# A change to a kernel

A Trainium2 kernel in Tile. Each change is traced through the code before it is run; then its result is given, and at the end why.

## The inputs

From the reference program:

~~~python
D_MODEL = 1024
BATCH = 1
SEQ = 256
DEPTH = 1
HEAD_DIM = 64
N_HEADS_A = D_MODEL // (2 * HEAD_DIM)
N_HEADS_B = D_MODEL // (2 * HEAD_DIM)
WIDTH_A = N_HEADS_A * HEAD_DIM
WIDTH_B = N_HEADS_B * HEAD_DIM
MIX_WIDTH = WIDTH_A + WIDTH_B
N_IDX_HEADS = 8
IDX_DIM = 64
TOPK_MAX = 256
D_FF = 2816
N_BUCKETS = 32
MAX_DISTANCE = 128
SPARSE_BLOCK = 32
SB_BLOCK = 128
N_SUBLAYERS = 3
N_MOD = 3 * N_SUBLAYERS
EPS = 1e-6
IN_SIZES = [WIDTH_A, WIDTH_A, WIDTH_A, N_IDX_HEADS * IDX_DIM, IDX_DIM, N_IDX_HEADS,
            WIDTH_B, WIDTH_B, WIDTH_B]
IN_COLS = sum(IN_SIZES)
IN_SPLITS = list(np.cumsum(IN_SIZES)[:-1])
FOURIER_GROUPS = 4
FOURIER_WIDTH = D_MODEL // 2
FOURIER_GROUP_DIM = FOURIER_WIDTH // FOURIER_GROUPS
MLA_HEADS = 8
QK_NOPE_DIM = 64
QK_ROPE_DIM = 32
V_HEAD_DIM = (D_MODEL // 2) // MLA_HEADS
Q_LORA_RANK = 384
KV_LORA_RANK = 256
Q_BLOCK = 128
ROPE_THETA = 10000.0
NORM_EPS = 1e-6
N_ADA = 9
SPLIT_1 = FOURIER_WIDTH
SPLIT_2 = SPLIT_1 + Q_LORA_RANK
def setup_inputs(seed=0):
    out = dict(first_inputs(seed))
    for name, value in second_inputs(seed + 1).items():
        if name != "x":
            out[name + "_2"] = value
    return out
def setup_inputs(seed=0):
    import zlib
    import numpy as np
    out = dict(_drawn_inputs(seed))
    spreads = {}
    factors = {'g_out_a': 5.218,
     'g_out_b': 5.179,
     'ada_b_2': 4.914,
     'ffn1_norm_2': 8.0,
     'mix_norm_2': 8.0,
     'q_norm_2': 8.0,
     'w_q_up_2': 8.0,
     'kv_norm_2': 8.0,
     'w_kv_up_2': 3.713,
     'w_mla_out_2': 3.765,
     'ffn2_norm_2': 55.033,
     'final_norm_2': 8.753}
    for name, (base, spread) in spreads.items():
        noise = np.random.default_rng([zlib.crc32(name.encode()), seed]).standard_normal(out[name].shape)
        drawn = base * np.exp(spread * noise) if base else spread * noise
        out[name] = __import__('jax').numpy.asarray(drawn.astype(out[name].dtype))
    for name, factor in factors.items():
        out[name] = (out[name] * factor).astype(out[name].dtype)
    return out
~~~

## The kernel

This version passes the check below. Parts that the changes do not touch are left out, as marked.

~~~python
import math
from contextlib import ExitStack
import numpy as np
import concourse.bass as bass
import concourse.bass_isa as bass_isa
import concourse.tile as tile
from concourse import mybir
from concourse._compat import with_exitstack
F32 = mybir.dt.float32
F32R = mybir.dt.float32r
I32 = mybir.dt.int32
AF = mybir.ActivationFunctionType
OP = mybir.AluOpType
AX = mybir.AxisListType
D = 1024
S = 256
DFF = 2816
NB = DFF // 256
EPS = 1e-6
BIG = 1.0e30
LOW = -3.0e38
# ... lines 22 to 37 left out
        self.srcs, self.a, self.n = [(src, 0, 1024)], 2, 1024
        self.vec, self.k0 = vec, k0
        self.raw = None
        self.steps = 2
class Vec:
    def __init__(self, blk, col, kind, g=None, factor=1.0, first=False):
        self.blk, self.col, self.kind, self.g, self.factor, self.first = blk, col, kind, g, factor, first
        self.acc = None
        self.nxt = None
@with_exitstack
def body(ctx: ExitStack, tc: tile.TileContext, I, K, out, upto=99):
    nc = tc.nc
    PE, ACT, DVE, POOL = nc.tensor, nc.scalar, nc.vector, nc.gpsimd
    cnt = [0]
    def T(pool, shape, dt, tag):
        cnt[0] += 1
        return pool.tile(shape, dt, tag=tag, name=f"{tag}_{cnt[0]}")
    const = ctx.enter_context(tc.tile_pool(name="const", bufs=1))
    rawp = ctx.enter_context(tc.tile_pool(name="rawp", bufs=RAWS))
    wp = ctx.enter_context(tc.tile_pool(name="wp", bufs=PIECES))
    accp = ctx.enter_context(tc.tile_pool(name="accp", bufs=2))
    modp = ctx.enter_context(tc.tile_pool(name="modp", bufs=1))
    nrm = ctx.enter_context(tc.tile_pool(name="nrm", bufs=2))
    ps = ctx.enter_context(tc.tile_pool(name="ps", bufs=2, space=bass.MemoryType.PSUM))
    dram = ctx.enter_context(tc.tile_pool(name="dram", bufs=1, space=bass.MemoryType.DRAM))
    def bank(tag):
        cnt[0] += 1
        return ps.tile([128, 512], F32, tag=tag, name=f"{tag}_{cnt[0]}", bufs=4 if tag == "acc" else 2)
    ctx.enter_context(tc.manual_schedule())
    h = const.tile([128, 2, D], F32, name="h")
    nTh = const.tile([128, 2, 8, 128], F32R, name="nTh")
    nTl = const.tile([128, 2, 8, 128], F32R, name="nTl")
    ident = const.tile([128, 128], F32, name="ident")
# ... lines 71 to 77 left out
    def gu_chunks(key, b, g, u):
        cs = [Chunk([(rows(g, k0, 4, b * 256, 256), 0, 256), (rows(u, k0, 4, b * 256, 256), 256, 256)],
                    4, 512, 2, 2) for k0 in (0, 4)]
        W[key, "gu", b] = [p for c in cs for p in c.pieces]
        return cs
    def mat_chunks(key, ap, kt, c0, n, users, k00=0):
        step = max(1, 2048 // n)
        per = max(1, 1024 // n)
        cs = []
        for k0 in range(0, kt, step):
            a = min(step, kt - k0)
            cs.append(Chunk([(rows(ap, k00 + k0, a, c0, n), 0, n)], a, n, per, users))
        W[key] = [p for c in cs for p in c.pieces]
        return cs
    def ffn_chunks(key, g, u, d):
        dcs = [mat_chunks((key, "d", b), d[b * 256:(b + 1) * 256], 2, 0, 1024, 2) for b in range(NB)]
# ... lines 94 to 99 left out
    adb = (I["b_ada"], I["ada_b_2"])
# ... lines 101 to 103 left out
    vecs = {}
    for p in range(6):
        blk, i = divmod(p, 3)
# ... lines 107 to 110 left out
    phase_vecs = []
# ... lines 112 to 116 left out
        vecs[a].nxt = vecs[b]
# ... lines 118 to 131 left out
    phase_w.append(
# ... lines 133 to 138 left out
        + mat_chunks("wm", I["w_mla_out_2"], 4, 0, 1024, 2)
        + mat_chunks("wo2", I["w_out_2"], 8, 0, 1024, 2))
    phase_w.append(ffn_chunks("f3", I["ffn2_w_gate_2"], I["ffn2_w_up_2"], I["ffn2_w_down_2"]))
    def spread(ws, as_):
        out, done = [], 0
        for i, c in enumerate(ws):
            out.append(c)
            want = min(len(as_), (i + 1) * len(as_) * 16 // (15 * len(ws)))
            while done < want:
                out.append(as_[done])
                done += 1
        return out
    loads = ada_chunks(vecs["S", 0]) + ada_chunks(vecs["A", 0])
    for p in range(min(6, upto)):
        loads += spread(phase_w[p], [c for v in phase_vecs[p] for c in ada_chunks(vecs[v])])
    items = []
    hold = []
    for c in loads:
        steps = [(c, i) for i in range(c.steps)]
        if isinstance(c, AdaChunk) and not c.vec.first:
            items.append(steps[0])
            hold.append(steps[1])
        else:
            for s in steps:
                items.append(s)
                if hold:
                    items.append(hold.pop(0))
    items += hold
    st = {"load": 0, "item": 0, "live": 0, "raw": 0}
    def load_more():
        while st["load"] < len(loads) and st["raw"] < RAWS:
# ... lines 170 to 174 left out
            c.view = v
            c.todo = c.steps
            st["load"] += 1
            st["raw"] += 1
    def finished(c):
        c.todo -= 1
# ... lines 181 to 205 stand in the diff
            v, k = c.vec, c.k0 + i
            DVE.scalar_tensor_tensor(v.acc, c.view[:, i, :], cvec[:, v.blk, k:k + 1], v.acc,
                                     op0=OP.mult, op1=OP.add)
            if k == 4 and v.nxt is not None and v.nxt.acc is None:
                vec_init(v.nxt)
            if k == 7 and not v.first:
                vec_finish(v)
            r = 0
        else:
            p = c.pieces[i]
            sz = p.n * c.n
            src = c.view[:, p.lo:p.lo + p.n, :]
            hi = T(wp, [128, 1024], F32R, "wh")[:, :sz].rearrange("p (a n) -> p a n", n=c.n)
            lo = T(wp, [128, 1024], F32R, "wl")[:, :sz].rearrange("p (a n) -> p a n", n=c.n)
            ACT.activation(hi, src, AF.Copy)
            DVE.tensor_tensor(lo, src, hi.bitcast(F32), op=OP.subtract)
            p.h, p.l = hi, lo
            st["live"] += 1
            r = 1
        st["item"] += 1
        finished(c)
        return r
    def blocked():
        if st["item"] >= len(items):
            return True
        c, i = items[st["item"]]
        return not isinstance(c, AdaChunk) and st["live"] >= PIECES
# ... lines 233 to 238 stand in the diff
            step()
    def done(p):
        p.left -= 1
        if p.left == 0:
            st["live"] -= 1
    def mm3(o, ah, al, bh, bl, first, last):
        PE.matmul(o, ah, bh, start=first, stop=False)
        PE.matmul(o, al, bh, start=False, stop=False)
        PE.matmul(o, ah, bl, start=False, stop=last)
# ... lines 248 to 255 left out
    def rstd_of(ssum, add):
        v = T(nrm, [128, 1], F32, "ms")
        r = T(nrm, [128, 1], F32, "rs")
        DVE.tensor_scalar(v, ssum[:, 0:1], ssum[:, 1:2], add, op0=OP.add, op1=OP.add)
        POOL.tensor_tensor(r, v, mhalf, op=OP.pow)
        return r
    def squares(src, ssum, c, n=512):
        cnt[0] += 1
        junk = nrm.tile([128, 512], F32, tag="junk", name=f"junk_{cnt[0]}", bufs=1)
        ACT.activation(junk[:, :n], src, AF.Square, accum_out=ssum[:, c:c + 1])
    rst = {}
    def stats(t):
        ssum = T(nrm, [128, 2], F32, "ss")
# ... lines 269 to 271 left out
    def update(t, accs, post):
        G = mod["G"]
        if post:
            ssum = T(nrm, [128, 2], F32, "ss")
# ... lines 276 to 279 left out
        s2 = T(nrm, [128, 2], F32, "ss")
        for c in range(2):
            cs = slice(c * 512, (c + 1) * 512)
            u = T(nrm, [128, 512], F32, "u")
            if post:
                DVE.scalar_tensor_tensor(u, accs[c], r, G[:, cs], op0=OP.mult, op1=OP.mult)
            else:
                DVE.tensor_tensor(u, accs[c], G[:, cs], op=OP.mult)
            DVE.tensor_tensor(h[:, t, cs], h[:, t, cs], u, op=OP.add)
            squares(h[:, t, cs], s2, c)
        yield
        rst[t] = rstd_of(s2, 1024 * EPS)
# ... lines 292 to 306 stand in the diff
        DVE.tensor_tensor(lo, src, hi.bitcast(F32), op=OP.subtract)
    def ffn(key, post, opening):
        with tc.tile_pool(name=key, bufs=2) as fp:
            acc = {}
            gus, hts = {}, {}
            def gu(t, b, j0, j1, tk=True):
                if j0 == 0:
                    gus[t, b] = bank("gu")
                o = gus[t, b]
                for j in range(j0, j1):
                    p = W[key, "gu", b][j]
                    need(p)
                    for kk in range(2):
                        k = 2 * j + kk
                        mm3(o, nTh[:, t, k, :], nTl[:, t, k, :], p.h[:, kk, :], p.l[:, kk, :], k == 0, k == 7)
                    done(p)
                if j1 == 4:
# ... lines 324 to 326 left out
                    DVE.tensor_tensor(hh, sg, o[:, 256:512], op=OP.mult)
# ... lines 328 to 330 left out
            def tr(t, b):
                hh = hts[t, b]
                pt = bank("tr")
                for i in range(2):
                    PE.transpose(pt[:, i * 128:(i + 1) * 128], hh[:, i * 128:(i + 1) * 128], ident)
# ... lines 336 to 338 left out
                split_T(hi, lo, pt, 256)
                hts[t, b] = hi, lo
            def dn(t, b, tk=True):
                if b == 0:
                    acc[t] = [bank("acc"), bank("acc")]
                hi, lo = hts.pop((t, b))
                for kk in range(2):
                    p = W[key, "d", b][kk]
                    need(p)
                    for c in range(2):
                        cs = slice(c * 512, (c + 1) * 512)
                        mm3(acc[t][c], hi[:, kk, :], lo[:, kk, :], p.h[:, 0, cs], p.l[:, 0, cs],
                            b == 0 and kk == 0, b == NB - 1 and kk == 1)
                    done(p)
                if tk:
                    tick()
            gu(0, 0, 0, 2), gu(0, 0, 2, 4), gu(0, 1, 0, 2), tr(0, 0), gu(0, 1, 2, 4)
            opening()
# ... lines 357 to 366 stand in the diff
            gu(1, b, 0, 2), tr(0, b), gu(1, b, 2, 3), dn(0, b)
            fin0 = update(0, acc[0], post)
            run(fin0, 1)
            gu(1, b, 3, 4)
            run(fin0, 1)
            dn(1, b - 2)
            run(fin0, 1)
            tr(1, b), dn(1, b - 1), dn(1, b)
            drain(fin0)
            return acc[1]
    for t in range(2):
        ACT.dma_start(h[:, t, :], I["x"][t * 128:(t + 1) * 128, :])
    craw = const.tile([128, 2, 8], F32, name="craw")
    for i, nme in enumerate(("c", "c_2")):
        ACT.dma_start(craw[:, i, :], I[nme].rearrange("o (k p) -> p (o k)", p=128))
    ACT.activation(cvec, craw, AF.Silu)
    POOL.memset(ident, 0.0)
    POOL.affine_select(out=ident, in_=ident, compare_op=OP.not_equal, fill=1.0, base=0,
                       pattern=[[-1, 128]], channel_multiplier=1)
    POOL.memset(mhalf, -0.5)
    vec_init(vecs["S", 0])
    vec_init(vecs["A", 0])
    load_more()
    with tc.tile_pool(name="start", bufs=1) as sp:
        gB = T(sp, [128, 1024], F32, "gB")
        POOL.dma_start(gB, vecs["A", 0].g.partition_broadcast(128))
        POOL.tensor_scalar(gB, gB, 32.0, 1.0, op0=OP.mult, op1=OP.mult)
# ... lines 394 to 396 left out
        POOL.dma_start(posi, I["positions_2"].rearrange("o (t p) -> p (o t)", p=128))
        invf = T(sp, [128, 16], F32, "invf")
        POOL.dma_start(invf, K["k_if"].partition_broadcast(128))
# ... lines 400 to 404 left out
        for t in range(2):
            for i in range(2):
                DVE.tensor_scalar(ang[:, i, t, :], invf, posf[:, t:t + 1], None, op0=OP.mult)
        kk = T(sp, [128, 2, 2, 16], F32, "kk")
        rnd = 12582912.0
        for i in range(2):
            DVE.tensor_scalar(kk[:, i], ang[:, i], 1.0 / (2 * math.pi), 0.25 * i, op0=OP.mult, op1=OP.add)
        DVE.tensor_scalar(kk, kk, rnd, None, op0=OP.add)
        DVE.tensor_scalar(kk, kk, rnd, None, op0=OP.subtract)
# ... lines 414 to 424 left out
        def first_mod(v):
            m = T(modp, [128, 1024], F32, "mod" + v.kind)
            for c in range(2):
                cs = slice(c * 512, (c + 1) * 512)
# ... lines 429 to 450 left out
    acc = ffn("f0", True, lambda: modulated(1))
# ... lines 452 to 456 left out
    def unit(t, key, n, o):
        k = 0
        for p in W[key]:
            need(p)
            for kk in range(p.n):
                mm3(o, nTh[:, t, k, :], nTl[:, t, k, :], p.h[:, kk, :], p.l[:, kk, :], k == 0, k == 7)
# ... lines 463 to 467 left out
    def stationary(key, dst, scale):
        for ct in range(4):
            if ct % 2 == 0:
                o = bank("gu")
            oo = o[:, (ct % 2) * 256:(ct % 2) * 256 + 256]
            k = 0
            for p in W[key]:
                need(p)
                for kk in range(p.n):
                    ws = slice(ct * 128, ct * 128 + 128)
                    PE.matmul(oo, p.h[:, kk, ws], nTh[:, :, k, :], start=k == 0, stop=False)
                    PE.matmul(oo, p.l[:, kk, ws], nTh[:, :, k, :], start=False, stop=False)
                    PE.matmul(oo, p.h[:, kk, ws], nTl[:, :, k, :], start=False, stop=k == 7)
# ... lines 481 to 483 left out
            if ct % 2 == 1:
                ACT.activation(dst[:, ct - 1:ct + 1, :], o.rearrange("p (a b) -> p a b", b=256), AF.Copy,
                               scale=scale)
            tick()
            yield
    def out_part(t, accs, key, oh, ol, first, last):
        n = len(W[key])
        for k, p in enumerate(W[key]):
            need(p)
            for c in range(2):
                cs = slice(c * 512, (c + 1) * 512)
                mm3(accs[c], oh(t, k), ol(t, k), p.h[:, 0, cs], p.l[:, 0, cs], first and k == 0, last and k == n - 1)
            done(p)
            if k % 2:
                tick()
            yield
    def mix1(opening):
        with tc.tile_pool(name="m4", bufs=8) as m4, tc.tile_pool(name="m1", bufs=1) as m1, \
                tc.tile_pool(name="m2", bufs=4) as m2:
# ... lines 503 to 518 stand in the diff
                o = bank("gu")
                unit(t, key, 512, o)
                ACT.activation(dst[:, t, :], o, AF.Copy)
            def proj_ki(t):
                o = bank("gu")
                unit(t, "kiwi", 72, o[:, :72])
                ssum = T(nrm, [128, 2], F32, "ss")
                squares(o[:, 0:64], ssum, 0, 64)
                v = T(nrm, [128, 1], F32, "ms")
                r = T(nrm, [128, 1], F32, "rs")
                DVE.tensor_scalar(v, ssum[:, 0:1], 1.0 / 64, EPS, op0=OP.mult, op1=OP.add)
                POOL.tensor_tensor(r, v, mhalf, op=OP.pow)
                kin = tmp(128)
                for i in range(2):
                    DVE.scalar_tensor_tensor(kin[:, i * 64:(i + 1) * 64], o[:, 0:64], r, gk, op0=OP.mult, op1=OP.mult)
                DVE.tensor_scalar(wi[:, t, :], o[:, 64:72], float(512 ** -0.5), None, op0=OP.mult)
                return kin
            def ki_T(t, kin):
                pt = bank("tr")
                PE.transpose(pt[:, :128], kin, ident)
                ACT.activation(kiT[:, t * 128:(t + 1) * 128], pt[:, :128], AF.Copy)
            proj_v(0, "va", va), proj_v(0, "vb", vb)
            kin0 = proj_ki(0)
            opening()
            proj_v(1, "va", va), proj_v(1, "vb", vb)
            kin1 = proj_ki(1)
            qiT = big([128, 4, 256])
            qi = stationary("qi", qiT, 1.0)
            run(qi, 2)
            ki_T(0, kin0), ki_T(1, kin1)
            drain(qi)
            pb = bank("tr")
            PE.matmul(pb[:8, :384], relb, oneh, start=True, stop=True)
# ... lines 552 to 563 stand in the diff
                    o = bank("acc")
                    for e in range(nh):
                        pr, ct = place(h0 + e)
                        PE.matmul(o[:, e * w:(e + 1) * w], qiT[pr, ct, t * 128:(t + 1) * 128], kiT[pr, 0:w],
                                  start=True, stop=True)
# ... lines 569 to 579 stand in the diff
                    m8 = T(m2, [128, 8], F32, "m8")
                    DVE.max(m8, sc[t])
                    DVE.match_replace(sc[t], in_to_replace=m8, in_values=sc[t], imm_value=TAKEN)
# ... lines 583 to 590 stand in the diff
            while run(kb, 1):
                run(ch[0], 1)
                run(ch[1], 1)
# ... lines 594 to 604 stand in the diff
                yield from ka
                drain(ch[1])
            fl = filler()
            def sb_z(g):
                zA, zB = bank("acc"), bank("acc")
# ... lines 610 to 618 stand in the diff
                ACT.activation(L, L, AF.Exp, scale=-1.0)
# ... lines 620 to 632 stand in the diff
                          L[:, 512:768].rearrange("p (e t) -> p e t", e=2), start=False, stop=True,
                          skip_group_check=True)
                PE.matmul(zB[:, 0:256], tri, L[:, 512:768], start=False, stop=True, skip_group_check=True)
# ... lines 636 to 642 stand in the diff
                    hs = slice(head(2 * g + e) * 64, head(2 * g + e) * 64 + 64)
                    o0 = zB[:, 256 + e * 64:256 + e * 64 + 64]
                    o1 = zB[:, 384 + e * 64:384 + e * 64 + 64]
                    PE.matmul(o0, aT[:, e * 256:e * 256 + 128], vb[:, 0, hs], start=True, stop=True)
                    PE.matmul(o1, aT[:, e * 256 + 128:e * 256 + 256], vb[:, 0, hs], start=True, stop=False)
                    PE.matmul(o1, aT[:, 512 + e * 128:512 + e * 128 + 128], vb[:, 1, hs], start=False, stop=True)
                h0 = head(2 * g)
                DVE.tensor_copy(ob.rearrange("p t (h d) -> p t h d", d=64)[:, :, h0:h0 + 3:2, :],
                                zB[:, 256:512].rearrange("p (t e d) -> p t e d", t=2, e=2))
# ... lines 652 to 657 left out
                a[g] = sb_a(g, *z[g])
                run(fl, 1)
                sb_o(g, z[g][1], a[g])
                if g + 2 < 4:
                    z[g + 2] = sb_z(g + 2)
            drain(fl)
# ... lines 664 to 670 stand in the diff
                POOL.tensor_tensor(bias0[:, q * 4:q * 4 + 4], bias[q][:, :, 128:256],
                                   sc[0].unsqueeze(1).to_broadcast([128, 4, 128]), op=OP.add)
            for q in range(2):
# ... lines 674 to 680 stand in the diff
                v = T(nrm, [128, 1], F32, "ms")
                r = T(nrm, [128, 1], F32, "rs")
                DVE.tensor_scalar(v, ssum[:, 0:1], 1.0 / 512, EPS, op0=OP.mult, op1=OP.add)
                POOL.tensor_tensor(r, v, mhalf, op=OP.pow)
                on = T(nrm, [128, 512], F32, "u")
                DVE.scalar_tensor_tensor(on, o[:, t, :], r, gob[:, gi, :], op0=OP.mult, op1=OP.mult)
                yield
                pt = bank("tr")
                for i in range(4):
                    PE.transpose(pt[:, i * 128:(i + 1) * 128], on[:, i * 128:(i + 1) * 128], ident)
                split_T(nTh[:, t, k0:k0 + 4, :], nTl[:, t, k0:k0 + 4, :], pt, 512)
                yield
            hb = [head_norm(t, ob, 1, 4) for t in range(2)]
            run(hb[0], 1)
            run(hb[1], 1)
            oa = big([128, 2, 512])
            def logits(t, h0):
                nh = 4 - 2 * t
                w = 128 * (t + 1)
                o = bank("gu")
                for e in range(nh):
                    pr, ct = place(h0 + e)
                    PE.matmul(o[:, e * w:(e + 1) * w], qaT[pr, ct, t * 128:(t + 1) * 128], kaT[pr, ct, 0:w],
                              start=True, stop=True)
                lg = tmp(512)
                lg3 = lg.rearrange("p (e s) -> p e s", s=w)
                DVE.tensor_tensor(lg3, o.rearrange("p (e s) -> p e s", s=w),
                                  (bias[h0 // 4][:, h0 % 4:h0 % 4 + nh, :] if t else bias0[:, h0:h0 + nh, :]), op=OP.add)
                nm = T(m2, [128, 4], F32, "nm")
                DVE.tensor_reduce(nm[:, :nh], lg3, op=OP.max, axis=AX.X, negate=True)
                for e in range(nh):
                    ACT.activation(lg3[:, e, :], lg3[:, e, :], AF.Exp, bias=nm[:, e:e + 1],
                                   accum_out=den[t][:, head(h0 + e):head(h0 + e) + 1])
                return lg
            def weigh(t, h0, p, o, v):
                nh = 4 - 2 * t
                pt = bank("tr")
                for i in range(4):
                    PE.transpose(pt[:, i * 128:(i + 1) * 128], p[:, i * 128:(i + 1) * 128], ident)
                pT = tmp(512)
                ACT.activation(pT, pt, AF.Copy)
                yield
                for e in range(nh):
                    hs = slice(head(h0 + e) * 64, head(h0 + e) * 64 + 64)
                    for s in range(t + 1):
                        i = e * (t + 1) + s
                        PE.matmul(o[:, hs], pT[:, i * 128:(i + 1) * 128], v[:, s, hs], start=s == 0, stop=s == t)
                yield
            den = {t: T(m1, [128, 8], F32, f"den{t}") for t in range(2)}
            rec = {t: T(m1, [128, 8], F32, f"rec{t}") for t in range(2)}
            acc0 = [bank("acc"), bank("acc")]
            b0 = out_part(0, acc0, "wob", lambda t, k: nTh[:, t, 4 + k, :], lambda t, k: nTl[:, t, 4 + k, :], True, False)
# ... lines 733 to 745 left out
            for i, (t, h0) in enumerate(seq):
# ... lines 747 to 753 left out
                if prev is not None:
# ... lines 755 to 765 left out
            drain(out_part(0, acc0, "woa", lambda t, k: nTh[:, t, k, :], lambda t, k: nTl[:, t, k, :], False, True))
            fin0 = update(0, acc0, True)
            drain(norms[1])
            acc1 = [bank("acc"), bank("acc")]
            p1 = out_part(1, acc1, "wob", lambda t, k: nTh[:, t, 4 + k, :], lambda t, k: nTl[:, t, 4 + k, :], True, False)
            while run(p1, 1):
                run(fin0, 1)
            drain(fin0)
            drain(out_part(1, acc1, "woa", lambda t, k: nTh[:, t, k, :], lambda t, k: nTl[:, t, k, :], False, True))
            return acc1
    acc = mix1(opening)
# ... lines 777 to 781 left out
    acc = ffn("f1", True, opening)
# ... lines 783 to 787 left out
    acc = ffn("f2", False, opening)
# ... lines 789 to 791 left out
        return
    opening = between(acc, False)
    def mix2(opening):
        with tc.tile_pool(name="x4", bufs=11) as x4, tc.tile_pool(name="x1", bufs=1) as x1p, \
                tc.tile_pool(name="x2", bufs=3) as x2:
# ... lines 797 to 809 stand in the diff
            def rope(dst, src, t, heads):
                c = cosb[:, t, :].unsqueeze(1).to_broadcast([128, heads, 16])
                s = sinb[:, t, :].unsqueeze(1).to_broadcast([128, heads, 16])
                x1, x2_ = src[:, :, 0:16], src[:, :, 16:32]
                a = tmp(heads * 32).rearrange("p (a b) -> p a b", b=32)
                DVE.tensor_tensor(a[:, :, 0:16], x2_, s, op=OP.mult)
                DVE.tensor_tensor(a[:, :, 16:32], x1, s, op=OP.mult)
                DVE.tensor_tensor(dst[:, :, 0:16], x1, c, op=OP.mult)
                DVE.tensor_tensor(dst[:, :, 16:32], x2_, c, op=OP.mult)
                DVE.tensor_tensor(dst[:, :, 0:16], dst[:, :, 0:16], a[:, :, 0:16], op=OP.subtract)
                DVE.tensor_tensor(dst[:, :, 16:32], dst[:, :, 16:32], a[:, :, 16:32], op=OP.add)
            def latents(t):
                o = bank("gu")
                unit(t, "z1a", 512, o)
                o2 = bank("gu")
                unit(t, "z1b", 160, o2[:, :160])
                ssum = T(nrm, [128, 4], F32, "ss4")
# ... lines 827 to 829 left out
                ms = T(nrm, [128, 2], F32, "ms2")
                r = T(nrm, [128, 2], F32, "rs2")
                DVE.tensor_scalar(ms[:, 0:1], ssum[:, 0:1], 1.0 / 384, EPS, op0=OP.mult, op1=OP.add)
                DVE.tensor_tensor(ms[:, 1:2], ssum[:, 1:2], ssum[:, 2:3], op=OP.add)
                DVE.tensor_scalar(ms[:, 1:2], ms[:, 1:2], 1.0 / 256, EPS, op0=OP.mult, op1=OP.add)
# ... lines 835 to 837 left out
                DVE.scalar_tensor_tensor(l[:, 0:384], o[:, 0:384], r[:, 0:1], gl[:, 0:384], op0=OP.mult, op1=OP.mult)
                DVE.scalar_tensor_tensor(l[:, 384:512], o[:, 384:512], r[:, 1:2], gl[:, 384:512], op0=OP.mult, op1=OP.mult)
                DVE.scalar_tensor_tensor(l[:, 512:640], o2[:, 0:128], r[:, 1:2], gl[:, 512:640], op0=OP.mult, op1=OP.mult)
                rope(kr[:, t:t + 1, :], o2[:, 128:160].unsqueeze(1), t, 1)
                lat[t] = l
            def four_in(t):
                o = bank("gu")
# ... lines 845 to 849 left out
            def lat_T(t):
                l = lat[t]
                pt = bank("tr")
                for i in range(3):
                    PE.transpose(pt[:, i * 128:(i + 1) * 128], l[:, i * 128:(i + 1) * 128], ident)
                split_T(qlh[:, t], qll[:, t], pt, 384)
                pt = bank("tr")
                for i in range(2):
                    PE.transpose(pt[:, i * 128:(i + 1) * 128], l[:, 384 + i * 128:512 + i * 128], ident)
                split_T(klh[:, t], kll[:, t], pt, 256)
            def up(t):
                qs[t], ks[t] = big([128, 8, 96]), big([128, 8, 96])
                oq = [bank("acc"), bank("acc")]
# ... lines 863 to 868 left out
                for c in range(2):
                    ACT.activation(qs[t][:, c * 4:c * 4 + 4, :], oq[c][:, :384].rearrange("p (a b) -> p a b", b=96),
                                   AF.Copy, scale=float(96 ** -0.5))
                tick()
                ok = [bank("acc"), bank("acc")]
# ... lines 874 to 883 left out
                DVE.tensor_copy(ks[t][:, :, 64:96], kr[:, t:t + 1, :].to_broadcast([128, 8, 32]))
                qr = tmp(256).rearrange("p (a b) -> p a b", b=32)
                rope(qr, qs[t][:, :, 64:96], t, 8)
                DVE.tensor_copy(qs[t][:, :, 64:96], qr)
                tick()
            latents(0)
            four_in(0)
            opening()
            latents(1)
            four_in(1)
            lat_T(0)
            fTh, fTl = big([128, 4, 256], F32R), big([128, 4, 256], F32R)
            def four1(g):
                o = bank("acc")
                for s in range(2):
                    PE.matmul(o, U[:, s, g * 128:(g + 1) * 128], cs[:, s, :], start=s == 0, stop=s == 1)
                ab = tmp(512)
# ... lines 901 to 903 left out
            def four2(g, ab):
                if g % 2 == 0:
                    fo[0] = bank("tr")
                o = fo[0][:, (g % 2) * 256:(g % 2) * 256 + 256]
                PE.matmul(o, cd[:, 0:128], ab[:, 0:256], start=True, stop=False)
                PE.matmul(o, cd[:, 128:256], ab[:, 256:512], start=False, stop=True)
# ... lines 910 to 923 left out
            def gates(nme):
                for c in range(2):
                    for t in range(2):
                        o = bank("gu")
                        k = 0
                        for p in W[f"g{nme}{c}"]:
                            need(p)
                            for kk in range(p.n):
                                mm3(o, nTh[:, t, k, :], nTl[:, t, k, :], p.h[:, kk, :], p.l[:, kk, :], k == 0, k == 7)
# ... lines 933 to 944 left out
            def head_T(src, dst, t):
                for c in range(2):
                    pt = bank("tr")
# ... lines 948 to 988 left out
            def weigh(t, h0, p, o):
                pt = bank("tr")
# ... lines 991 to 1001 left out
            def attend(t):
                o = bank("acc")
                p = scores(t, 0)
                prev = None
                for h0 in range(0, 8, 2):
                    run(fl, 1)
                    nxt = scores(t, h0 + 2) if h0 < 6 else None
                    wg = weigh(t, h0, p, o)
                    run(wg, 1)
                    run(fl, 1)
                    if prev is not None:
# ... lines 1013 to 1017 left out
                ov = tmp(512)
                DVE.tensor_tensor(ov.rearrange("p (h d) -> p h d", d=64), o.rearrange("p (h d) -> p h d", d=64),
                                  rec[t].unsqueeze(2).to_broadcast([128, 8, 64]), op=OP.mult)
                run(fl, 1)
                pt = bank("tr")
                for i in range(4):
                    PE.transpose(pt[:, i * 128:(i + 1) * 128], ov[:, i * 128:(i + 1) * 128], ident)
                o2 = big([128, 2, 4, 128], F32R)
                oT[t] = o2[:, 0], o2[:, 1]
                split_T(oT[t][0], oT[t][1], pt, 512)
# ... lines 1028 to 1030 left out
            def mla_out(t):
                accs = [bank("acc"), bank("acc")]
                drain(out_part(t, accs, "wm", lambda t, k: oT[t][0][:, k, :], lambda t, k: oT[t][1][:, k, :], True, True))
                for c in range(2):
                    cc = slice(c * 512, (c + 1) * 512)
                    w = th["b"][t][:, cc]
                    DVE.scalar_tensor_tensor(w, w, 1.0, accs[c], op0=OP.add, op1=OP.mult)
                    DVE.tensor_tensor(w, w, th["a"][t][:, cc], op=OP.add)
            def y_T(t):
                for c in range(2):
                    pt = bank("tr")
                    for i in range(4):
                        PE.transpose(pt[:, i * 128:(i + 1) * 128], th["b"][t][:, c * 512 + i * 128:c * 512 + i * 128 + 128],
                                     ident)
                    split_T(nTh[:, t, c * 4:c * 4 + 4, :], nTl[:, t, c * 4:c * 4 + 4, :], pt, 512)
            mla_out(0)
            mla_out(1)
            y_T(0)
            accs = {0: [bank("acc"), bank("acc")]}
            o0 = out_part(0, accs[0], "wo2", lambda t, k: nTh[:, t, k, :], lambda t, k: nTl[:, t, k, :], True, True)
            run(o0, 3)
            y_T(1)
            drain(o0)
            fin0 = update(0, accs[0], False)
            accs[1] = [bank("acc"), bank("acc")]
            o1 = out_part(1, accs[1], "wo2", lambda t, k: nTh[:, t, k, :], lambda t, k: nTl[:, t, k, :], True, True)
            while run(o1, 1):
# ... lines 1058 to 1060 left out
    acc = mix2(opening)
    if upto == 5:
        drain(update(1, acc, False))
        leave()
        return
    opening = between(acc, False)
# ... lines 1067 to 1073 stand in the diff
        for c in range(2):
            cs = slice(c * 512, (c + 1) * 512)
            u = T(nrm, [128, 512], F32, "u")
            DVE.scalar_tensor_tensor(u, h[:, t, cs], rst[t], mod["F"][:, cs], op0=OP.mult, op1=OP.mult)
            nc.sync.dma_start(out[t * 128:(t + 1) * 128, cs], u)
# ... lines 1079 to 1081 left out
NAMES = ["x", "c", "w_ada", "b_ada", "g_pre", "g_post", "w_ffn_gate", "w_ffn_up", "w_ffn_down", "w_in", "g_kidx",
         "rel_bias", "g_out_a", "g_out_b", "w_out", "c_2", "positions_2", "ada_w_2", "ada_b_2", "ffn1_norm_2",
         "ffn1_w_gate_2", "ffn1_w_up_2", "ffn1_w_down_2", "mix_norm_2", "w_in_2", "q_norm_2", "w_q_up_2", "kv_norm_2",
         "w_kv_up_2", "w_fourier_out_2", "w_mla_out_2", "w_out_2", "ffn2_norm_2", "ffn2_w_gate_2", "ffn2_w_up_2",
         "ffn2_w_down_2", "final_norm_2"]
# ... lines 1087 to 1089 left out
def tables():
    s = np.arange(256)
    th = 2 * np.pi * (np.outer(s, s) % 256) / 256
    cs = np.concatenate([np.cos(th), np.sin(th)], axis=1).astype(np.float32)
# ... lines 1094 to 1096 left out
    cd = np.concatenate([np.cos(ph) * f, -np.sin(ph) * f], axis=1).astype(np.float32)
# ... lines 1098 to 1104 left out
    return {"k_cs": cs, "k_cd": cd, "k_oh": oh, "k_if": inv[None, :]}
def kernel(upto=99, **inputs):
# ... lines 1107 to 1109 left out
    arrays, I, K = {}, {}, {}
    for n in NAMES:
        a = np.ascontiguousarray(inputs[n])
        arrays["in_" + n] = a
        ap = nc.dram_tensor("in_" + n, a.shape, mybir.dt.from_np(a.dtype), kind="ExternalInput").ap()
# ... lines 1115 to 1118 left out
        I[n] = ap
    for n, a in tables().items():
        arrays[n] = np.ascontiguousarray(a)
        K[n] = nc.dram_tensor(n, a.shape, F32, kind="ExternalInput").ap()
# ... lines 1123 to 1127 left out
~~~

## The check

Each version is built for the chip and then run in the instruction-level simulator with its race detector on. The run must end, and the outputs must be finite and agree with the reference within bounds. A version can fail by a data race, a semaphore race, a deadlock, NaN or inf, wrong values, a read of memory that it has not written, or a refusal by the build. The simulator fills memory that was never written with NaN and refuses most reads of bytes that still belong to an earlier tile. Tile gives a tile its slot at its first write; tiles of one tag take their slots in the order in which the code first writes them, while other ready work may be reordered; a deadlock over slots is found when the kernel is built.

## Change 1, to the kernel above

~~~diff
--- before.py
+++ after.py
@@ -181,25 +181,40 @@
         if c.todo == 0:
             st["raw"] -= 1
             load_more()
+    jobs = []
+    calm = [False]
     def vec_init(v):
+        while len(jobs) > 8:
+            jobs.pop(0)()
         v.acc = T(accp, [128, 1024], F32, "acc")
         POOL.memset(v.acc, 0.0)
-        POOL.dma_start(v.acc[0:1, :], adb[v.blk][:, v.col * 1024:(v.col + 1) * 1024])
+        nc.sync.dma_start(v.acc[0:1, :], adb[v.blk][:, v.col * 1024:(v.col + 1) * 1024])
     mod = {}
     def vec_finish(v):
-        m = T(modp, [128, 1024], F32, "mod" + v.kind)
-        mod[v.kind] = m
-        POOL.partition_all_reduce(m, v.acc, 128, bass_isa.ReduceOp.add)
-        if v.kind == "A":
-            POOL.dma_start(v.acc, v.g.partition_broadcast(128))
-            POOL.tensor_scalar(m, m, 1.0, 32.0, op0=OP.add, op1=OP.mult)
-            POOL.tensor_tensor(m, m, v.acc, op=OP.mult)
-        if v.kind == "G":
+        def reduce(q):
+            if q == 0:
+                v.m = mod[v.kind] = T(modp, [128, 1024], F32, "mod" + v.kind)
+            cs = slice(q * 256, (q + 1) * 256)
+            POOL.partition_all_reduce(v.m[:, cs], v.acc[:, cs], 128, bass_isa.ReduceOp.add)
+            if q == 3 and v.g is not None:
+                nc.sync.dma_start(v.acc, v.g.partition_broadcast(128))
+        def scale(q):
+            m = v.m[:, q * 256:(q + 1) * 256]
+            if v.kind == "A":
+                POOL.tensor_scalar(m, m, 1.0, 32.0, op0=OP.add, op1=OP.mult)
+            else:
+                POOL.tensor_scalar(m, m, v.factor, 1.0, op0=OP.mult, op1=OP.mult)
             if v.g is not None:
-                POOL.dma_start(v.acc, v.g.partition_broadcast(128))
-            POOL.tensor_scalar(m, m, v.factor, 1.0, op0=OP.mult, op1=OP.mult)
-            if v.g is not None:
-                POOL.tensor_tensor(m, m, v.acc, op=OP.mult)
+                POOL.tensor_tensor(m, m, v.acc[:, q * 256:(q + 1) * 256], op=OP.mult)
+        for q in range(4):
+            jobs.append(lambda q=q: reduce(q))
+        if v.kind != "S":
+            for q in range(4):
+                jobs.append(lambda q=q: scale(q))
+    def settle(n=99):
+        while n > 0 and jobs:
+            jobs.pop(0)()
+            n -= 1
     def step():
         c, i = items[st["item"]]
         if isinstance(c, AdaChunk):
@@ -233,6 +248,8 @@
     def tick(n=1):
         while n > 0 and not blocked():
             n -= step()
+        if calm[0]:
+            settle(1)
     def need(p):
         while p.h is None:
             assert not blocked(), "weights wait for room"
@@ -292,15 +309,18 @@
         yield
     def modulated(t):
         r = rst[t]
-        for q in range(4):
-            cs = slice(q * 256, (q + 1) * 256)
-            xq = T(nrm, [128, 256], F32, "xq")
-            DVE.scalar_tensor_tensor(xq, h[:, t, cs], r, mod["A"][:, cs], op0=OP.mult, op1=OP.mult)
-            DVE.tensor_tensor(xq, xq, mod["S"][:, cs], op=OP.add)
-            pt = bank("tr")
-            for i in range(2):
-                PE.transpose(pt[:, i * 128:(i + 1) * 128], xq[:, i * 128:(i + 1) * 128], ident)
-            split_T(nTh[:, t, 2 * q:2 * q + 2, :], nTl[:, t, 2 * q:2 * q + 2, :], pt, 256)
+        pts = {}
+        for q in range(5):
+            if q < 4:
+                cs = slice(q * 256, (q + 1) * 256)
+                xq = T(nrm, [128, 256], F32, "xq")
+                DVE.scalar_tensor_tensor(xq, h[:, t, cs], r, mod["A"][:, cs], op0=OP.mult, op1=OP.mult)
+                DVE.tensor_tensor(xq, xq, mod["S"][:, cs], op=OP.add)
+                pts[q] = bank("tr")
+                for i in range(2):
+                    PE.transpose(pts[q][:, i * 128:(i + 1) * 128], xq[:, i * 128:(i + 1) * 128], ident)
+            if q > 0:
+                split_T(nTh[:, t, 2 * q - 2:2 * q, :], nTl[:, t, 2 * q - 2:2 * q, :], pts.pop(q - 1), 256)
     def split_T(hi, lo, pt, n):
         src = pt[:, :n].rearrange("p (a b) -> p a b", b=128)
         ACT.activation(hi, src, AF.Copy)
@@ -357,10 +377,10 @@
             dn(0, 0), gu(1, 0, 0, 2), tr(0, 1), gu(1, 0, 2, 4), dn(0, 1)
             gu(1, 1, 0, 2), tr(1, 0), gu(1, 1, 2, 4), dn(1, 0)
             for b in range(2, NB - 1):
+                calm[0] = b < NB - 2
                 gu(0, b, 0, 2), tr(1, b - 1), gu(0, b, 2, 4)
-                if b < NB - 2 or True:
-                    if b - 1 < NB - 3:
-                        dn(1, b - 1)
+                if b - 1 < NB - 3:
+                    dn(1, b - 1)
                 gu(1, b, 0, 2), tr(0, b), gu(1, b, 2, 4), dn(0, b)
             b = NB - 1
             gu(0, b, 0, 2), tr(1, b - 1), gu(0, b, 2, 4)
@@ -503,16 +523,33 @@
             big = lambda shape, dt=F32: T(m4, shape, dt, "m4")
             tmp = lambda n: T(m2, [128, 768], F32, "tmp")[:, :n]
             relb = T(m1, [32, 8], F32, "relb")
-            POOL.dma_start(relb, I["rel_bias"])
+            nc.sync.dma_start(relb, I["rel_bias"])
             oneh = tmp(384)[:32]
-            POOL.dma_start(oneh, K["k_oh"])
+            nc.sync.dma_start(oneh, K["k_oh"])
             gk = T(m1, [128, 64], F32, "gk")
-            POOL.dma_start(gk, I["g_kidx"].partition_broadcast(128))
+            nc.sync.dma_start(gk, I["g_kidx"].partition_broadcast(128))
             va, vb = big([128, 2, 512]), big([128, 2, 512])
             def head(i):
                 return 2 * (i % 4) + i // 4
             def place(i):
                 return slice((i // 4) * 64, (i // 4) * 64 + 64), i % 4
+            tri = T(m1, [128, 128], F32, "tri")
+            nones = T(m1, [128, 128], F32, "nones")
+            POOL.memset(nones, -1.0)
+            POOL.affine_select(out=tri, in_=nones, compare_op=OP.is_ge, fill=0.0, base=0,
+                               pattern=[[-1, 128]], channel_multiplier=1)
+            after32 = tmp(128)
+            POOL.memset(after32, 0.0)
+            POOL.affine_select(out=after32, in_=after32, compare_op=OP.is_ge, fill=-float(2 ** 100), base=-1,
+                               pattern=[[1, 128]], channel_multiplier=-1)
+            after = T(m1, [128, 128], F32R, "after")
+            identr = T(m1, [128, 128], F32R, "identr")
+            DVE.tensor_copy(after, after32)
+            DVE.tensor_copy(identr, ident)
+            causal = T(m1, [128, 256], F32, "causal")
+            POOL.memset(causal, 0.0)
+            POOL.affine_select(out=causal, in_=causal, compare_op=OP.is_ge, fill=LOW, base=128,
+                               pattern=[[-1, 256]], channel_multiplier=1)
             kiT = T(m1, [128, 256], F32, "kiT")
             wi = T(m1, [128, 2, 8], F32, "wi")
             def proj_v(t, key, dst):
@@ -552,12 +589,10 @@
             bsb = tmp(384)[:8]
             DVE.tensor_copy(bsb, pb[:8, :384])
             bdr = dram.tile([8, 128, 384], F32, name="bdr")
-            POOL.dma_start(bdr, bsb.unsqueeze(1).to_broadcast([8, 128, 384]))
+            nc.sync.dma_start(bdr, bsb.unsqueeze(1).to_broadcast([8, 128, 384]))
             qbT, kbT = big([128, 4, 256]), big([128, 4, 256])
             qb, kb = stationary("qb", qbT, 0.125), stationary("kb", kbT, 1.0)
             sc = {0: T(m1, [128, 128], F32, "sc0"), 1: T(m1, [128, 256], F32, "sc1")}
-            for t in range(2):
-                POOL.memset(sc[t], 0.0)
             for t, nh in ((1, 2), (0, 4)):
                 w = 512 // nh
                 for h0 in range(0, 8, nh):
@@ -569,11 +604,9 @@
                     rl = tmp(512)
                     ACT.activation(rl, o, AF.Relu)
                     for e in range(nh):
-                        DVE.scalar_tensor_tensor(sc[t], rl[:, e * w:(e + 1) * w], wi[:, t, head(h0 + e):head(h0 + e) + 1], sc[t],
-                                                 op0=OP.mult, op1=OP.add)
+                        DVE.scalar_tensor_tensor(sc[t], rl[:, e * w:(e + 1) * w], wi[:, t, head(h0 + e):head(h0 + e) + 1],
+                                                 sc[t] if h0 + e else causal[:, 256 - w:256], op0=OP.mult, op1=OP.add)
                     run(qb, 1)
-                POOL.affine_select(out=sc[t], in_=sc[t], compare_op=OP.is_ge, fill=LOW, base=128 * t,
-                                   pattern=[[-1, w]], channel_multiplier=1)
             def choose(t):
                 w = 128 * (t + 1)
                 for i in range(8):
@@ -583,8 +616,7 @@
                     if i % 2:
                         yield
                 DVE.tensor_scalar(sc[t], sc[t], -3.2e38, -BIG, op0=OP.is_gt, op1=OP.mult)
-                POOL.affine_select(out=sc[t], in_=sc[t], compare_op=OP.is_ge, fill=-BIG, base=128 * t,
-                                   pattern=[[-1, w]], channel_multiplier=1)
+                DVE.tensor_tensor(sc[t], sc[t], causal[:, 256 - w:256], op=OP.add)
                 yield
             ch = [choose(1), choose(0)]
             drain(qb)
@@ -594,11 +626,6 @@
             qaT, kaT = big([128, 4, 256]), big([128, 4, 256])
             qa, ka = stationary("qa", qaT, 0.125), stationary("ka", kaT, 1.0)
             ob = big([128, 2, 512])
-            tri = T(m1, [128, 128], F32, "tri")
-            nones = T(m1, [128, 128], F32, "nones")
-            POOL.memset(nones, -1.0)
-            POOL.affine_select(out=tri, in_=nones, compare_op=OP.is_ge, fill=0.0, base=0,
-                               pattern=[[-1, 128]], channel_multiplier=1)
             def filler():
                 yield from qa
                 drain(ch[0])
@@ -610,9 +637,13 @@
                 for e in range(2):
                     pr, ct = place(2 * g + e)
                     PE.matmul(zA[:, e * 256:(e + 1) * 256], kbT[pr, ct, 0:128], qbT[pr, ct, 0:256],
-                              start=e == 0, stop=True, skip_group_check=True)
+                              start=e == 0, stop=False, skip_group_check=True)
                     PE.matmul(zB[:, e * 128:(e + 1) * 128], kbT[pr, ct, 128:256], qbT[pr, ct, 128:256],
-                              start=e == 0, stop=True, skip_group_check=True)
+                              start=e == 0, stop=False, skip_group_check=True)
+                PE.matmul(zA.rearrange("p (e t) -> p e t", e=2)[:, :, 0:128], identr, after.unsqueeze(1).to_broadcast([128, 2, 128]), start=False, stop=True,
+                          skip_group_check=True)
+                PE.matmul(zB[:, 0:256].rearrange("p (e t) -> p e t", e=2), identr, after.unsqueeze(1).to_broadcast([128, 2, 128]), start=False, stop=True,
+                          skip_group_check=True)
                 L = tmp(768)
                 ACT.activation(L[:, 0:512], zA, AF.Abs)
                 ACT.activation(L[:, 512:768], zB[:, 0:256], AF.Abs)
@@ -620,13 +651,7 @@
                 ACT.activation(L, L, AF.Ln, bias=1.0)
                 DVE.scalar_tensor_tensor(L[:, 0:512], zA, 0.0, L[:, 0:512], op0=OP.max, op1=OP.add)
                 DVE.scalar_tensor_tensor(L[:, 512:768], zB[:, 0:256], 0.0, L[:, 512:768], op0=OP.max, op1=OP.add)
-                below(L)
                 return zA, zB, L
-            def below(L):
-                for v in (L[:, 0:512].rearrange("p (e t) -> p e t", e=2)[:, :, 0:128],
-                          L[:, 512:768].rearrange("p (e t) -> p e t", e=2)):
-                    POOL.affine_select(out=v, in_=v, compare_op=OP.is_ge, fill=0.0, base=-1,
-                                       pattern=[[0, 2], [1, 128]], channel_multiplier=-1)
             def sb_a(g, zA, zB, L):
                 PE.matmul(zA, tri, L[:, 0:512], start=False, stop=False, skip_group_check=True)
                 PE.matmul(zA.rearrange("p (e t) -> p e t", e=2)[:, :, 128:256], nones,
@@ -636,7 +661,6 @@
                 aT = tmp(768)
                 ACT.activation(aT[:, 0:512], zA, AF.Exp)
                 ACT.activation(aT[:, 512:768], zB[:, 0:256], AF.Exp)
-                below(aT)
                 return aT
             def sb_o(g, zB, aT):
                 for e in range(2):
@@ -664,7 +688,7 @@
             bias = []
             for q in range(2):
                 bias.append(big([128, 4, 256]))
-                POOL.dma_start(bias[q], bass.AP(tensor=bdr.tensor, offset=bdr.offset + 127 + q * 128 * 384,
+                nc.sync.dma_start(bias[q], bass.AP(tensor=bdr.tensor, offset=bdr.offset + 127 + q * 128 * 384,
                                                 ap=[[383, 128], [2 * 128 * 384, 4], [1, 256]]))
             bias0 = big([128, 8, 128])
             for q in range(2):
@@ -674,7 +698,7 @@
                 POOL.tensor_tensor(bias[q], bias[q], sc[1].unsqueeze(1).to_broadcast([128, 4, 256]), op=OP.add)
             gob = big([128, 2, 512])
             for i, nme in enumerate(("g_out_a", "g_out_b")):
-                POOL.dma_start(gob[:, i, :], I[nme].partition_broadcast(128))
+                nc.sync.dma_start(gob[:, i, :], I[nme].partition_broadcast(128))
             def head_norm(t, o, gi, k0):
                 ssum = T(nrm, [128, 2], F32, "ss")
                 squares(o[:, t, :], ssum, 0)
@@ -797,13 +821,13 @@
             big = lambda shape, dt=F32: T(x4, shape, dt, "x4")
             tmp = lambda n: T(x2, [128, 512], F32, "tmp")[:, :n]
             gl = big([128, 640])
-            POOL.dma_start(gl[:, 0:384], I["q_norm_2"].partition_broadcast(128))
-            POOL.dma_start(gl[:, 384:640], I["kv_norm_2"].partition_broadcast(128))
+            nc.sync.dma_start(gl[:, 0:384], I["q_norm_2"].partition_broadcast(128))
+            nc.sync.dma_start(gl[:, 384:640], I["kv_norm_2"].partition_broadcast(128))
             U = big([128, 2, 512])
             cs = big([128, 2, 512])
-            POOL.dma_start(cs, K["k_cs"].rearrange("(t p) c -> p t c", p=128))
+            nc.sync.dma_start(cs, K["k_cs"].rearrange("(t p) c -> p t c", p=128))
             cd = big([128, 256])
-            POOL.dma_start(cd, K["k_cd"])
+            nc.sync.dma_start(cd, K["k_cd"])
             kr = T(x1p, [128, 2, 32], F32, "kr")
             th = {"a": {}, "b": {}}
             lat, qs, ks = {}, {}, {}
@@ -1067,7 +1091,7 @@
     def last_opening():
         opening()
         mod["F"] = T(modp, [128, 1024], F32, "modA")
-        POOL.dma_start(mod["F"], I["final_norm_2"].partition_broadcast(128))
+        nc.sync.dma_start(mod["F"], I["final_norm_2"].partition_broadcast(128))
         POOL.tensor_scalar(mod["F"], mod["F"], 32.0, 1.0, op0=OP.mult, op1=OP.mult)
     acc = ffn("f3", False, last_opening)
     def final(t):
~~~

### Trace

1. Hunks in order.
   - `vec_init`/`vec_finish`: reductions and scalings become closures in `jobs`. Touches `accp` tag "acc" (2 slots) and `modp` tags modS, modA and modG (1 slot each). DMAs move to `nc.sync`.
   - `tick`: runs one job when `calm[0]` is true.
   - `modulated`: split_T trails by one quarter, with two "tr" banks in flight.
   - `ffn` loop: sets `calm[0]`; the `or True` disappears.
   - `mix1` constants: `tri`/`nones` move earlier; `after32`, `after`, `identr` and `causal` are new.
   - Index scores: the memset and affine_select on `sc` give way to `causal`.
   - `choose`: adds `causal` in place of an affine_select.
   - `sb_z`/`sb_a`: `below` is replaced by mask matmuls into zA and zB.
   - Bias, gob, mix2 and final DMAs move to `nc.sync`.

2. `modulated`. Trip q=0 writes bank 0. Trip q=1 writes bank 1, then splits pts[0] into columns 0:2. Trip q=2 needs a third "tr" bank; the split of pts[0] was emitted one trip earlier, so its release precedes in the code. Trip q=4 only splits pts[3] into 6:8. At most two banks are live against 2 buffers. `xq` has two buffers, and each is read by its own transposes. This closes on `pts.pop(q - 1)`.

3. `causal`. Element (p, j) keeps 0 when 128 + p − j >= 0, else LOW.
   - For t=1, w=256, the slice 0:256 gives j <= p+128. For t=0, w=128, the slice 128:256 gives j <= p. Both equal the removed affine_selects.
   - The first product (h0+e = 0) takes `causal` as in1, so `sc` is written before it is read. LOW plus a score of ordinary size rounds to LOW.
   - In `choose`, −1e30 + −3e38 stays above −3.4e38, so it is finite. A later Exp gives 0, and unmasked entries get +0. Values hold.

4. Mask matmul. `after32` keeps 0 where t − p − 1 >= 0, else −2^100: the same condition as `below`. identr is the identity, so zA columns e*256..+128 and zB columns 0:256 gain −2^100 where masked.
   - Flags: e=0 has start=True and clears the bank's bits; e=1 then overwrites columns whose bits are clear. The mask, start=False, adds onto set bits, as the Trainium skill's PSUM page states.
   - Numbers: Abs gives 2^100, Exp(−2^100) gives 0, Ln(1) gives 0, and max(z,0) gives 0, so L is 0 there. Later Exp of about −2^100 gives 0. No infinity arises.
   - Both operands are F32R, written by DVE copies. The output has 256 columns and stays in one bank. Closed.

5. `after32 = tmp(128)`. m2 has four slots: oneh, after32, kin0, kin1, then bsb. bsb is fifth and follows the matmul that reads oneh. after32 is released after one copy. No hold. m1 grows by 512+512+1024 bytes; the total cannot be formed because RAWS and PIECES are unseen.

6. DMAs on `nc.sync` touch ordinary SBUF or DRAM tiles whose dependencies Tile tracks. Reading `bdr` back after writing it is ordered by the tile dependency on `bdr`. No cast is involved for F32 sources.

7. Who runs `jobs`? Three places: `while len(jobs) > 8` in vec_init, `settle(1)` in `tick` under `calm[0]`, and `settle` itself. The hunk offsets account for every line added, so no omitted line changed, and an unchanged line cannot call a name that did not exist before. `settle()` with its default 99 therefore has no caller. `calm[0]` starts False, is True for b=2..8 (NB=11, range(2,10), b < 9), and False from b=9. Hence no job runs through `tick` in mix1 or mix2.

8. Must vectors finish during mix1? Lines 107-110 and 112-116 are left out, but the other code fixes it. `mod` has one entry per kind. The next phase's S and A must be finished after mix1's `modulated` calls read the present ones and before the following `modulated`. mix1's own G must come after f0's last `update` and before `fin0 = update(0, acc0, True)`. In the earlier kernel vec_finish assigned `mod` at that very point in the code, so three vec_finish calls fall in the mix1 stretch.

9. Run of `accp` there, with u finished, v being accumulated and w following. At u's k=7, vec_finish(u) only appends jobs: 8 for kind A or G, 4 for S. Steps of v follow; at v's k=4, `vec_init(v.nxt)` runs.
   - If u is G or A: jobs are any residue (at most 8 from before) plus u's 8. The loop pops down to 8, which are exactly u's eight; none of u's reductions is emitted.
   - If u is S: at most 8 remain, and FIFO order leaves S's four reductions among them.
   - Then `v.acc = T(accp, ...)` for w and `POOL.memset(v.acc, 0.0)`. The two slots hold u.acc and v.acc. v.acc is still accumulated at k=5..7, so w must take u.acc's slot.

10. Does anything release u.acc before that memset? Its remaining accessors are `POOL.partition_all_reduce(v.m[:, cs], v.acc[:, cs], ...)` and, when a gain exists, the DMA into v.acc and the products reading it. They are emitted later than w's memset, on the same POOL queue. Under `tc.manual_schedule()` the code order is presumably the queue order. The memset waits for the release, and the release waits for POOL instructions behind the memset: a cycle.

11. Could reordering save it? If POOL work could be moved ahead of the memset, the slot cycle might open. A second effect remains: for a vector that goes through `vec_finish`, `mod[v.kind]` is set only inside reduce(0). In mix1 at most 8 jobs stay queued after each vec_init, and the last finished vector's jobs are then left unrun. The next opening's `modulated` runs before `calm[0]` turns True, so it would read the previous phase's mod tile: finite but wrong values. No printed line drains `jobs` before a reader.

12. Does the ffn itself escape? With calm ticks, one job per tick, roughly eight jobs may drain between u's k=7 and v's k=4, so a cycle there is only possible. Ada chunks stretch to about 31 of 33 weight chunks, and calm ends at b=9, so late vectors may be left undrained too.

13. Weighing. Masks, causal terms and bank rotation hold. The undrained `jobs` queue fails in every mix stretch. First met is the slot cycle on `accp`, found when the kernel is built; wrong values from a stale `mod` entry are next if the scheduler escapes it. The forecast is a deadlock.

Verdict before the run: it deadlocks (chance of passing: 6 in 100).

### Result

The version deadlocked.

~~~text
DeadlockException: Deadlock detected!
Tile acc_422_1977 (needed by I-1978, InstMemset from kernel.py::190) is waiting for a slot of tag 'acc' of pool 'accp' (bufs=2); all of that tag's slots are held by acc_219_1072, acc_306_1516.
If the tiles on a line above must be live at the same time, raise bufs= for their tag or give some of them another tag.
  line 1148, in kernel: with tile.TileContext(nc) as tc:
~~~

## Trying a fix

Steps 9 and 10 found it: `acc_422` is w, its `InstMemset` the one in `vec_init`, and `acc_219` and `acc_306` are u and v. `vec_init` must drain `jobs` wholly; step 11's stale `mod` entries need `settle()` in `modulated` and `update`.

~~~diff
--- before.py
+++ after.py
@@ -185,6 +185,5 @@
     calm = [False]
     def vec_init(v):
-        while len(jobs) > 8:
-            jobs.pop(0)()
+        settle()
         v.acc = T(accp, [128, 1024], F32, "acc")
         POOL.memset(v.acc, 0.0)
@@ -288,4 +287,5 @@
         rst[t] = rstd_of(ssum, 1024 * EPS)
     def update(t, accs, post):
+        settle()
         G = mod["G"]
         if post:
@@ -310,4 +310,5 @@
     def modulated(t):
         r = rst[t]
+        settle()
         pts = {}
         for q in range(5):
~~~

With `jobs` empty before w's memset, every access to u.acc stands earlier in the code, so two slots suffice. At each printed reader `mod` then holds what the earlier kernel held, since jobs only run later than `vec_finish` did, in the same order. No tile is added. The remaining risks are faults the deadlock hid: the F32R mask matmuls, or a left-out reader of `mod`. A pass is likely. Chance of passing: 80 in 100.

The patched version passed the check.

The pass confirms that the three `settle()` calls together remove the deadlock; the patched version was not run on a chip. The patch cures the fault. The stale `mod` read is not proven. It gives up part of the spreading: jobs that no calm tick has run are emitted in one burst.

## Why change 1 failed

The rule of a slot at first write comes from the stated check, and the message, which names the memset, agrees with it: when all of a tag's slots are held, a tile's first write waits until an earlier tile of its tag is released, and the release waits for every access to that tile. That the reductions are not moved ahead of the memset is inferred from the deadlock. The earlier kernel called `POOL.partition_all_reduce` inside `vec_finish`, at `k == 7`, before the next `vec_init`.

On a chip. The build stops while the instructions are being ordered, so no program exists and nothing reaches a chip.

The trace in hindsight. Steps 9 and 10 decided it. Step 10 is false in one detail: it puts all the remaining accessors on the POOL queue, but `reduce` issues the DMA into `v.acc` from `nc.sync`. The reductions and products are on POOL, so the cycle stands. Step 8 rested partly on the left-out lines that build `phase_vecs`, and step 10's "presumably" on queue order was a guess. The result confirms the cycle on `accp`, but the message does not say whether the stuck memset falls in the FFN or in `mix1`, so step 12's possible FFN cycle stays open. Step 11's second fault, a stale `mod` entry, was never seen in a run, since the failing version stopped in the build. The patched version rules it out at the printed readers of A, S and G: `modulated` and `update` drain `jobs` before they read `mod`.

To carry over. When accesses to a pooled tile, reads or writes, are deferred into a queue of closures, check that the queue is emptied of that tile's accesses before a later first write of its tag needs the slot. A loop that only caps the queue's length can leave exactly those accesses behind.
